# A change to a kernel

A Trainium2 kernel in raw Bass. Each change is traced through the code before it is run; then its result is given, and at the end why.

## The inputs

From the reference program:

~~~python
D_MODEL = 1024
BATCH = 1
SEQ = 256
DEPTH = 2
N_A_LAYERS = max(1, DEPTH // 2)
N_B_LAYERS = DEPTH - N_A_LAYERS
DIFF_HEADS = 8
DIFF_QK_DIM = 64
DIFF_V_DIM = 2 * DIFF_QK_DIM
T5_BUCKETS = 32
T5_MAX_DISTANCE = 128
MLA_HEADS = 16
MLA_QK_NOPE = 128
MLA_QK_ROPE = 64
MLA_V_DIM = 128
MLA_Q_LORA = 512
MLA_KV_LORA = 256
ROPE_BASE = 10000.0
D_FF = 2816
CONV_WIDTH = 3
PLE_DIM = 256
Q_BLOCK = 128
RMS_EPS = 1e-6
NEG_INF = -1e30
POS_OFFSET_MAX = 1024
GRID_W = 64
CTX_LEN = 256
N_MIXERS = 2
HEAD_DIM = 64
NORM_EPS = 1e-6
ATTN_SCALE = HEAD_DIM ** -0.5
A_HEADS = 16
A_KV_HEADS = 4
A_GROUP = A_HEADS // A_KV_HEADS
A_WIDTH = A_HEADS * HEAD_DIM
A_KV_WIDTH = A_KV_HEADS * HEAD_DIM
A_IN = 2 * A_WIDTH + 2 * A_KV_WIDTH
ROPE_THETA = 10000.0
ROPE_AXIS_DIM = HEAD_DIM // 2
ROPE_HALF = ROPE_AXIS_DIM // 2
B_HEADS = 16
B_WIDTH = B_HEADS * HEAD_DIM
B_IN = 4 * B_WIDTH
WIN_R = 8
WIN_C = 16
N_A_LAYERS_2 = (DEPTH + N_MIXERS - 1) // N_MIXERS
N_B_LAYERS_2 = DEPTH // N_MIXERS
def setup_inputs(seed=0):
    out = dict(first_inputs(seed))
    for name, value in second_inputs(seed + 1).items():
        if name != "x":
            out[name + "_2"] = value
    return out
def setup_inputs(seed=0):
    import zlib
    import numpy as np
    out = dict(_drawn_inputs(seed))
    spreads = {}
    factors = {'a_lam_k1': 8.0,
     'a_lam_q2': 8.0,
     'kv_norm': 4.726,
     'ckv_norm': 4.801,
     'k_nope_norm': 8.0,
     'k_pe_norm': 8.0,
     'b_cq_norm': 8.0,
     'b_q_nope_norm': 8.0,
     'b_q_pe_norm': 8.0,
     'ffn_conv_b': 3.682,
     'ple_norm': 6.194,
     'ctx_2': 4.431,
     'norm_g_2': 8.0,
     'b_mod_2': 8.0,
     'a_q_norm_g_2': 8.0,
     'a_k_norm_g_2': 8.0,
     'b_rpb_2': 64.0,
     'final_norm_g_2': 7.911}
    for name, (base, spread) in spreads.items():
        noise = np.random.default_rng([zlib.crc32(name.encode()), seed]).standard_normal(out[name].shape)
        drawn = base * np.exp(spread * noise) if base else spread * noise
        out[name] = __import__('jax').numpy.asarray(drawn.astype(out[name].dtype))
    for name, factor in factors.items():
        out[name] = (out[name] * factor).astype(out[name].dtype)
    return out
~~~

## The kernel

This version passes the check below. Parts that the changes do not touch are left out, as marked.

~~~python
import math
from contextlib import ExitStack
import numpy as np
import concourse.bass as bass
from concourse import mybir
F32 = mybir.dt.float32
F32R = mybir.dt.float32r
BF16 = mybir.dt.bfloat16
I32 = mybir.dt.int32
ACT = mybir.ActivationFunctionType
ALU = mybir.AluOpType
AX = mybir.AxisListType.X
P = 128
T = 256
D = 1024
KD = D // P
FF = 2816
FT = FF // P
PT = 8
PW = PT * P
# ... lines 21 to 25 left out
RMS = 6
PLAIN = 16
CHUNKS = 8
# ... lines 29 to 85 left out
TBLOCKS, TVALS = _b, _v
WIDE = [("q", 0, START["a_q"] + 4), ("q", 1, START["a_q"] + 8), ("kv", 0, START["a_kv"] + 4)]
TDIM = {"dq": 512, "uqp": 64, "uqn": 128, "ukn": 128}
AT_UNITS = {"l0": 16, "l1": 16, "a": 32, "b": 16}
AT_JOBS = {"l0": 8, "l1": 8, "a": 16, "b": 8}
AU0, AJ0 = {}, {}
_u = _j = 0
for _s in ("l0", "l1", "a", "b"):
# ... lines 94 to 96 left out
def attn_units(s):
    out = []
    if s in ("l0", "l1"):
# ... lines 100 to 109 left out
def program(nc, x_tok, wst, wmod, vec, cst, x_t, ctx_t, p_t, pos, pos4, tab, rpb, lam4, grow, y_t):
    with ExitStack() as ctx:
# ... lines 112 to 115 left out
        RAW = sb("RAW", [P, RAWS, PW])
        WH = sb("WH", [P, SPL, PW], F32R)
        WL = sb("WL", [P, SPL, PW], F32R)
# ... lines 119 to 138 left out
        SC = sb("SC", [P, KD, 32])
# ... lines 140 to 188 left out
        RN = mv[:, 6144:12288].rearrange("p (s c) -> p s c", s=RMS)
# ... lines 190 to 211 left out
        QG = {"l0": SM[:, 8:9], "l1n": SM[:, 9:10], "l1p": SM[:, 10:11], "a": SM[:, 11:12]}
        def att(s, j):
            if s == "l0":
                return ATT[:, j % 2, 0:2, :].unsqueeze(1)
            if s == "l1":
# ... lines 217 to 236 left out
        RO = ctx.enter_context(nc.psum_tensor("R", [P, 1024], F32))
        A = [AA[:, 512 * i:512 * i + 512] for i in range(4)]
        R, O = RO[:, 0:512], RO[:, 512:1024]
        ST = [R, O]
# ... lines 241 to 269 left out
        m_zero, m_sil, m_used, m_y, m_tr, m_ok = (sem("m_zero"), sem("m_sil"), sem("m_used"), sem("m_y"), sem("m_tr"),
                                                  sem("m_ok"))
        m_raw = [sem(f"m_raw{i}") for i in range(RMS)]
# ... lines 273 to 284 left out
        for name, m in (("l0", 8), ("l0_o", 8), ("ffn0", 8), ("pg0", 8), ("l1", 16),
# ... lines 286 to 290 left out
        SUMMED = {"ffn0": RSQ, "pg0": RSQ, "l1": RSQ, "ac": ATP, "ffn1": RSQ, "pg1": RSQ, "a": RSQ}
        for name, k in (("l0", 0), ("ffn0", 1), ("pg0", 2), ("l1", 3), ("ac", 5), ("ffn1", 4), ("pg1", 6),
# ... lines 293 to 297 left out
        for name in ("l1", "pg1", "a"):
            SQP[name] = SQP["pg0"]
        SUM0 = {"pg0": 6, "l1": 7, "pg1": 21, "a": 22}
        SQ0 = {"pg0": 0, "l1": 4, "pg1": 8, "a": 12}
# ... lines 302 to 337 left out
        def _(pe):
            mm = nc.tensor.matmul
# ... lines 340 to 342 left out
            def mm3(out, lh, ll, rh, rl, start, stop):
                mm(out, lh, rh, start=start, stop=False, skip_group_check=True)
                mm(out, lh, rl, start=False, stop=False, skip_group_check=True)
                return mm(out, ll, rh, start=False, stop=stop, skip_group_check=True)
# ... lines 347 to 359 left out
            def gemm_unit(u, p, first, kt, x, ncol, width=T, xh=XH, xl=XL, fresh=None, per=1, out=None):
                if out is None:
                    out = bank(u)
                i = first
                for c in range(ncol):
                    for k in range(kt):
                        if i % PT == 0:
                            take(p + i // PT)
                        if c == 0:
                            x_come(fresh, k, kt, per)
                        wh, wl = wtile((p + i // PT) % SPL, i % PT)
# ... lines 371 to 378 left out
                        if i % PT == PT - 1:
                            m.then_inc(w_used, 1)
                        i += 1
            def row_stats(name, out=R, part=None, halves=False):
                n0, m, _ = RSW[name]
                for i in range(m) if part is None else part:
# ... lines 385 to 387 left out
                    for j in range(2):
                        if halves:
                            pe.wait_ge(fin_sq, j + 1)
                        k = mm(out[:, 0:T], ONES, sq[:, j * T:(j + 1) * T],
                               start=(i == 0 and j == 0), stop=(i == m - 1 and j == 1), skip_group_check=True)
                    k.then_inc(row_mm, 1)
            def row_parts(name, late):
                n0, m, _ = RSW[name]
                for i, part in enumerate((0, 3) if late else (3, 0)):
# ... lines 397 to 400 left out
                    for j in range(2):
                        k = mm(R[:, 0:T], ONES, SQP[name][part][:, j * T:(j + 1) * T], start=(i == 0 and j == 0),
                               stop=(i == 1 and j == 1), skip_group_check=True)
# ... lines 404 to 409 left out
            def col_stats(name, out, squares):
                n0, m, _ = RSW[name]
                for i in range(m):
                    pe.wait_ge(row_sq, n0 + i + 1)
                    for j in range(2):
                        for tt in range(2):
                            k = mm(out[:, 2 * tt:2 * tt + 2], squares[i][:, j * T + tt * P:j * T + tt * P + P],
                                   ONES[:, 0:2], start=(i == 0 and j == 0 and tt == 0), stop=(i == m - 1 and j == 1),
                                   skip_group_check=True)
# ... lines 419 to 442 left out
                        midway()
            def token_turn(u):
                for tt in range(2):
                    b = TBLK[u] + tt
                    pe.wait_ge(tm_ap, b + 1)
                    if u:
                        pe.wait_ge(tm_ev, b - 1)
                        pe.wait_ge(tm_xl, min(b - TBLK[0] - 1, 4))
                    for i in range(3 if TOKEN[u][0] == "ckv" else 4):
                        m = nc.tensor.transpose(A[2 + tt][:, i * P:(i + 1) * P], TOK[:, tt, i * P:(i + 1) * P], IDT)
                    m.then_inc(tm_tr, 1)
            fills = [0]
            def modulate(vectors, buf, start, stop):
                for g in range(4):
                    m = mm(O[32 * g:32 * g + 32, :], vectors, RM[:, buf, g, :], start=start, stop=stop, skip_group_check=True)
# ... lines 458 to 473 stand in the diff
                for q in range(4):
                    m = nc.tensor.transpose(dst[:, q * P:(q + 1) * P], YS[:, q * P:(q + 1) * P], IDT)
                m.then_inc(m_tr, 1)
            def rotate(r, rot, src, banks=A):
                if r >= 2:
                    pe.wait_ge(rp_a, r - 1)
                mm(banks[r % 2][:, 0:T], rot, src, start=True, stop=True, skip_group_check=True).then_inc(rp_mm, 1)
            def head_unit(tag, order, width, ready):
                kt = max(k for _, k in order) + 1
                done = 0
                for n, (c, k) in enumerate(order):
                    i = c * kt + k
                    pe.wait_ge(w_hi, START[tag] + i // PT + 1)
                    pe.wait_ge(w_lo, START[tag] + i // PT + 1)
                    ready(k)
                    wh, wl = wtile((START[tag] + i // PT) % SPL, i % PT)
                    dst = A[c][:, 0:width]
                    if width == 2 * T:
                        dst = dst.rearrange("p (a t) -> p a t", a=2)
                        xk, xr = X2H[:, k, :, :], X2L[:, k, :, :]
                    else:
                        xk, xr = XH[:, k, :], XL[:, k, :]
                    m = mm3(dst, wh, wl, xk, xr, k == 0, k == kt - 1)
                    left = [c2 * kt + k2 for c2, k2 in order[n + 1:]] + [len(order)]
                    now = min(left) // PT
                    if now > done:
                        m.then_inc(w_used, now - done)
                        done = now
                    yield
# ... lines 503 to 509 stand in the diff
                    if behind is not None and n > len(units):
                        advance(behind, meanwhile[n - len(units) - 1])
                    if n < len(units):
                        a = AU0[s] + n
# ... lines 514 to 521 stand in the diff
                            a = AU0[s] + n - 2
                            for u, copied in ready:
                                if n - 2 == u:
                                    pe.wait_ge(tm_v, copied)
                            pe.wait_ge(at_p, a + 1)
                            if a >= 1:
                                pe.wait_ge(at_tc, a)
                            for c in range(width):
                                for k in range(nk):
                                    m = nc.tensor.transpose(ST[c][:, k * P:(k + 1) * P],
                                                            PRB[a % 3][:, c, k * P:(k + 1) * P], IDT)
                            m.then_inc(at_t, 1)
                    def values():
                        if n >= 3 and units[n - 3][4]:
                            p, qt, nk, job, last = units[n - 3]
                            pe.wait_ge(at_tc, AU0[s] + n - 2)
                            j = AJ0[s] + job
                            if j >= 2:
                                pe.wait_ge(at_g, j - 1)
                            value(G[j % 2], att(s, j), units[n - 3]).then_inc(at_pv, 1)
                    if s == "a":
                        turn()
                        values()
                    else:
                        values()
                        turn()
            def distances(c):
# ... lines 549 to 557 left out
                near, far = A[2 * (c % 2)], A[2 * (c % 2) + 1]
                for j in range(16):
                    for i in range(3):
                        mm(near[:, 16 * j:16 * j + 16], STEP[c][:, j * T:j * T + P],
                           TABB[:, i, 0:2, :].rearrange("p g h -> p (g h)"), start=(i == 0), stop=(i == 2),
                           skip_group_check=True)
                    for i in range(3):
                        m = mm(far[:, 32 * j:32 * j + 32], STEP[c][:, j * T + P:(j + 1) * T],
                               TABB[:, i, :, :].rearrange("p g h -> p (g h)"), start=(i == 0), stop=(i == 2),
                               skip_group_check=True)
                m.then_inc(t_mm, 1)
            def first_unit(u, at4):
# ... lines 570 to 573 left out
                for k in range(KD):
# ... lines 575 to 577 left out
                    x_come(XS["l0"] if u == 0 else None, k, KD)
# ... lines 579 to 606 left out
            def scores_l0(out, unit):
                h, qt, nk, *_ = unit
                for c in range(2):
                    m = mm(out[c][:, 0:nk * P], QT[64 * c:64 * c + 64, h, qt * P:(qt + 1) * P],
                           KT0[64 * c:64 * c + 64, h, 0:nk * P], start=True, stop=True, skip_group_check=True)
                return m
            def value_l0(out, pt, unit):
                h = unit[0]
                for qt in range(2):
                    for k in range(qt + 1):
                        m = mm(out[:, qt * P:(qt + 1) * P], pt[:, 0, k, qt * P:(qt + 1) * P], V0[:, k, h * P:(h + 1) * P],
                               start=(k == 0), stop=(k == qt), skip_group_check=True)
                return m
            def heads_turn(g):
                for tt in range(2):
                    pe.wait_ge(hn_ok, 2 * g + tt + 1)
                    for i in range(4):
                        m = nc.tensor.transpose(A[2 * g + tt][:, i * P:(i + 1) * P],
                                                OTOK[:, tt, (4 * g + i) * P:(4 * g + i + 1) * P], IDT)
# ... lines 626 to 639 stand in the diff
            turn_modulators(A[0], 1)
            def ffn(layer):
                tag = f"ffn{layer}"
                p0, u0 = START[tag], U0[tag]
                hb = FT * layer
                def hidden(par, pslot, bslot, free, p):
                    pe.wait_ge(bank_free[bslot], free)
                    for c in range(2):
                        take(p + c)
                        for k in range(KD):
                            wh, wl = wtile((pslot + c) % SPL, k)
                            m = mm3(G[bslot][:, c * T:(c + 1) * T], wh, wl, XH[:, k, :], XL[:, k, :],
                                    k == 0, k == KD - 1)
                        m.then_inc(w_used, 1)
                def down(par, pslot, ready, p, first, last):
                    take(p)
                    pe.wait_ge(f_h, ready)
                    for c in range(KD):
                        wh, wl = wtile(pslot % SPL, c)
                        m = mm3(A[c // 2][:, (c % 2) * T:(c % 2 + 1) * T], wh, wl, HH[:, par, :], HL[:, par, :],
                                first and c % 2 == 0, last)
# ... lines 661 to 679 left out
                v0 = CHUNKS // 2 * layer
# ... lines 681 to 700 left out
            def ple(layer):
# ... lines 702 to 708 left out
                for u in range(4):
# ... lines 710 to 713 left out
                    if u == 0:
                        row_parts(b, False)
                        turn_modulators(O, 2 + layer)
            ffn(0)
            ple(0)
            def scores_l1(out, unit):
                p, qt, nk, *_ = unit
                for c in range(2):
                    mm(out[c][:, 0:nk * P], QT[:, 2 * p + c, qt * P:(qt + 1) * P], KN[:, 2 * p + c, 0:nk * P],
                       start=True, stop=False, skip_group_check=True)
                for c in range(2):
                    mm(out[c][:, 0:nk * P], QP[64 * c:64 * c + 64, p, qt * P:(qt + 1) * P],
                       KP[64 * c:64 * c + 64, 0:nk * P], start=False, stop=False, skip_group_check=True)
                for c in range(2):
                    m = mm(out[c][:, qt * P:(qt + 1) * P], IDTB, CAUSALB, start=False, stop=True, skip_group_check=True)
                return m
            def value_l1(out, pt, unit):
                p = unit[0]
                for c in range(2):
                    for k in range(2):
                        hd = 2 * p + c
                        m = mm(out[:, c * T + k * P:(c + 1) * T], VA[:, k, hd * P:(hd + 1) * P], pt[:, c, k, k * P:T],
                               start=(c == 0 and k == 0), stop=(k == 1), skip_group_check=True)
                return m
            for u, (name, g, kt, panels) in enumerate(TOKEN):
                if u == len(TOKEN) - 1:
# ... lines 740 to 742 left out
                    attention("l1", scores_l1, value_l1, last=2)
                if name == "dq":
                    token_unit(u, 0, 512, 2, XS["l1"] - KD)
                    col_stats("l1", R, [RSQ[:, 0, :]])
                elif name == "ckv":
                    evacuated(pe, U0["pg0"] + 2)
                    evacuated(pe, U0["pg0"] + 3)
                    token_unit(u, 8, 320, 3, XS["l1"], lambda: token_turn(0))
                elif name in ("uqp", "uqn"):
                    pe.wait_ge(tm_xl, 2)
                    token_unit(u, 0, 512, 2)
                else:
                    pe.wait_ge(tm_xl, 4)
                    token_unit(u, 4, 512, 2)
                if u >= 2 and TOKEN[u - 1][0] != "ukv":
                    token_turn(u - 1)
                if u == 4:
                    pe.wait_ge(m_ok, 2)
                if 4 <= u <= 8:
                    for r in range(2 * u - 8, min(2 * u - 6, 9)):
                        pe.wait_ge(tm_ev, TBLK[1] + 2 if r == 0 else TBLK[2 + (r - 1) // 4] + 2)
# ... lines 764 to 770 stand in the diff
                gemm_unit(U0["l1_o"] + u, START["l1_o"] + 4 * u, 0, 16, 0, 2)
                if u == 2:
                    row_stats("ac", R[:, T:2 * T])
            ffn(1)
            ple(1)
            def gemm_wide(tag, n, fresh=None, u0=0):
                for u in range(u0, n):
                    gemm_unit(U0[tag] + u, START[tag] + u, 0, KD, 0, 1, 512, X2H, X2L, fresh if u == 0 else None)
                    yield u
            sets = [A, [G[0][:, :], G[1][:, :], R, O], A]
            def context_ahead():
                for k in range(6):
                    p = WIDE[0][2] - 4 + k // 2
                    if k % 2 == 0:
                        take(p)
                    x_come(XS["ac"], k, KD)
# ... lines 787 to 813 left out
            def wide_turn(u):
                n = 2 if WIDE[u][0] == "kv" else 4
                for tt in range(4):
                    pe.wait_ge(tm_ap, TBLOCKS + 4 * u + tt + 1)
                    if n == 2:
                        pe.wait_ge(tm_v, TVALS + tt + 1)
# ... lines 820 to 822 left out
            def wide_rotate(u, banks):
                pe.wait_ge(tm_ev, TBLOCKS + 4 * u + 4)
                for i, bank_of in enumerate(banks):
                    src = Q2[:, 4 * u + i, 0:T] if u < 2 else K2[:, i, 0:T]
                    mm(bank_of[:, 0:T], ROT2, src, start=True, stop=True, skip_group_check=True).then_inc(rp_mm, 1)
# ... lines 828 to 837 left out
            def scores_a(out, unit):
                t, qt, nk, *_ = unit
                k0 = 0 if nk == 4 else T
                for c in range(2):
                    m = mm(out[c][:, 0:nk * P], Q2[64 * c:64 * c + 64, t, qt * P:(qt + 1) * P],
                           K2[64 * c:64 * c + 64, t // 4, k0:512], start=True, stop=True, skip_group_check=True)
                return m
            def value_a(out, pt, unit):
                t, qt, nk, *_ = unit
                for k in range(nk):
                    for c in range(2):
                        kv = 2 * (t // 4) + c
                        m = mm(out[64 * c:64 * c + 64, 0:T], V2[:, k + (0 if nk == 4 else 2), kv * 64:(kv + 1) * 64],
                               pt[:, c, k, :], start=(k == 0), stop=(k == nk - 1), skip_group_check=True)
                return m
            for u in gemm_wide("a_z", 8):
                if u == 1:
                    wide_turn(2)
                elif u == 3:
                    wide_rotate(2, ST)
                elif u == 6:
                    pe.wait_ge(tm_ev, TBLOCKS + 12)
                    pe.wait_ge(rp_ok, RP["a_k"] + 2)
                    attention("a", scores_a, value_a, last=2)
            first_o = head_unit("a_o", [(0, k) for k in range(KD)], 2 * T, lambda k: pe.wait_ge(at_o, 2 * k + 2))
# ... lines 863 to 869 stand in the diff
            def part_o(u, out, x):
                p = START["a_o"] + u
                take(p)
                for k in range(KD):
                    wh, wl = wtile(p % SPL, k)
                    m = mm3(out, wh, wl, XH[:, x + k, :], XL[:, x + k, :], k == 0, k == KD - 1)
                return m
            for u in range(5, 8):
                part_o(u, A[u - 4][:, 0:T], 0).then_inc(ao_x, 1)
                if u == 6:
                    row_stats("b", R, range(0, 2))
            for u in range(5, 8):
                part_o(u, bank(U0["a_o"] + u)[:, T:512], 8).then_inc(w_used, 1)
                if u == 5:
                    row_stats("b", R, range(2, 4))
            for u in range(4):
                gemm_unit(U0["b_q"] + u, START["b_q"] + 2 * u, 0, KD, 0, 2, fresh=XS["b"] if u == 0 else None)
                if u == 0:
                    row_stats("bc", O)
# ... lines 889 to 907 left out
            def scores_b(out, unit):
                t, qt, *_ = unit
                for c in range(2):
                    m = mm(out[c], QB[64 * c:64 * c + 64, t, qt * P:(qt + 1) * P], K2[64 * c:64 * c + 64, t, :],
                           start=True, stop=True, skip_group_check=True)
                return m
            def value_b(out, pt, unit):
                t = unit[0]
                for k in range(4):
                    for c in range(2):
                        hd = 2 * t + c
                        m = mm(out[64 * c:64 * c + 64, 0:T], V2[:, k, hd * 64:(hd + 1) * 64], pt[:, c, k, :],
                               start=(k == 0), stop=(k == 3), skip_group_check=True)
                return m
            def first_scores():
                pe.wait_ge(tm_v, TVALS + 8)
                attention("b", scores_b, value_b, last=2)
            value_unit(0)
            evacuated(pe, U0["b_k"] + 6)
# ... lines 927 to 933 stand in the diff
                row_stats("fin", R, range(u - 1, u))
            for c in range(2):
                p = START["b_o"] + 6 + c
                take(p)
                for j in range(KD):
                    wh, wl = wtile(p % SPL, j)
                    m = mm3(A[2 + c][:, 0:T], wh, wl, XH[:, j, :], XL[:, j, :], j == 0, j == KD - 1)
                m.then_inc(w_used, 1)
                if c == 0:
                    row_stats("fin", R, range(2, 3))
            row_stats("fin", R, range(3, 4), True)
        @block.vector
        def _(dv):
            v = nc.vector
            steps = [0]
# ... lines 949 to 990 left out
            def scaled(s, n):
                units = attn_units(s)
                nk = units[n - 1][2]
# ... lines 994 to 998 left out
                if s == "l0":
# ... lines 1000 to 1008 left out
            def attention(s, bias, take_out=None, first=0, last=None, done=0):
                units = attn_units(s)
                for n in range(first, len(units) + 4 if last is None else last):
                    if n < len(units):
                        a = AU0[s] + n
                        sc = lanes(a, units[n][2])
                        dv.wait_ge(at_s, a + 1)
                        b = bias(sc, units[n])
                        if b is not None:
                            biased[0] += 1
                            b.then_inc(at_b, 1)
                            dv.wait_ge(at_b, biased[0])
                        v.tensor_reduce(small(80, a, 2), sc, AX, ALU.max, negate=True).then_inc(at_mx, 1)
                    if max(1, done + 1) <= n <= len(units):
                        scaled(s, n)
                    if take_out is not None and n >= 4 and units[n - 4][4]:
                        un = units[n - 4]
                        j = AJ0[s] + un[3]
                        dv.wait_ge(at_pv, j + 1)
                        take_out(un, G[j % 2], j)
            def no_bias(sc, un):
                return None
            v.memset(SC[:, :, :], 0.0).then_inc(m_zero, 1)
# ... lines 1032 to 1058 left out
            for name, key, scale in (("aq", "l0", 0.125), ("qnope", "l1n", 192.0 ** -0.5), ("qpe", "l1p", 192.0 ** -0.5),
# ... lines 1060 to 1081 left out
            def masked_biases(c):
                dv.wait_ge(t_mm, c + 1)
                near, far = A[2 * (c % 2)], A[2 * (c % 2) + 1]
                at = slice(16 * c, 16 * c + 16)
                v.tensor_tensor(TBQ[:, 0, :, :, at], near[:, 0:T].rearrange("p (k g h) -> p h g k", g=2, h=8),
                                CAUSAL4[:, 2:4, at].unsqueeze(1).broadcast_to([P, 8, 2, 16]), ALU.add).then_inc(t_near, 1)
                v.tensor_tensor(TBF[:, :, :, at], far[:, :].rearrange("p (k g h) -> p h g k", g=4, h=8),
# ... lines 1089 to 1172 left out
            attention("l0", bias_l0, None, 0, 16)
            heads_summed(0)
            attention("l0", bias_l0, None, 16)
# ... lines 1176 to 1331 left out
            for u, (name, g, kt, panels) in enumerate(TOKEN):
                outs = [G[0][:, :], G[1][:, :]] if u % 2 else A[0:2]
                if u == 0:
                    ahead(START["l1_dq"] + 3)
                    dv.wait_ge(row_rt, RSW["l1"][2] + 1)
                    v.reciprocal(RCOL[:, :], RCOL[:, :]).then_inc(row_ok, 1)
                    dv.wait_ge(row_ok, RSW["l1"][2] + 1)
# ... lines 1339 to 1343 left out
                if u == len(TOKEN) - 1:
                    attention("l1", no_bias, None, 0, 2)
                    scaled("l1", 2)
# ... lines 1347 to 1359 left out
                elif u == 3:
                    modulators(2, O, [(0, 16, 0, 2), (1, 0, 2, 4)])
# ... lines 1362 to 1392 left out
            attention("l1", no_bias, out_l1, 2, 4, 2)
            ahead(START["l1_o"])
            attention("l1", no_bias, out_l1, 4, None, 2)
# ... lines 1396 to 1404 left out
            modulators(3, O, [(1, 8, 0, 4)])
            sets = [A, [G[0][:, :], G[1][:, :], R, O], A]
# ... lines 1407 to 1410 left out
            for u, (name, g, end) in enumerate(WIDE):
# ... lines 1412 to 1420 left out
                def applied(tt):
# ... lines 1422 to 1428 left out
                    if name == "kv":
                        dv.wait_ge(tm_v, TVALS + tt + 1)
# ... lines 1431 to 1447 left out
            attention("a", no_bias, None, 0, 2)
# ... lines 1449 to 1460 left out
            attention("a", no_bias, out_a, 2, None, 2)
# ... lines 1462 to 1518 left out
            attention("b", bias_b, None, 0, 2)
            scaled("b", 2)
            ahead(START["b_v"] + 7)
            attention("b", bias_b, out_b, 2, None, 2)
# ... lines 1523 to 1540 left out
        def _(ac):
# ... lines 1542 to 1556 left out
            def x_high(src, gain, xb, n, ready, free=None, k0=0):
                if free is not None:
                    ac.wait_ge(w_used, free)
                for k in range(k0, n):
                    ready(k)
# ... lines 1562 to 1566 left out
            def attention(s, out=None, first=0, last=None):
                units = attn_units(s)
                width = 1 if s == "l0" else 2
                for n in range(first, len(units) + 4 if last is None else last):
                    if 2 <= n <= len(units) + 1:
                        p, qt, nk, job, last = units[n - 2]
                        a = AU0[s] + n - 2
                        j = AJ0[s] + job
                        ac.wait_ge(at_t, a + 1)
                        if j >= 2:
                            ac.wait_ge(at_pv, j - 1)
                        q = qt % 2
                        act(att(s, j)[:, 0:width, 0:nk, q * P:(q + 1) * P],
                            RO[:, :].rearrange("p (l k q) -> p l k q", l=2, k=4)[:, 0:width, 0:nk, :],
                            ACT.Copy).then_inc(at_tc, 1)
                    if n < len(units):
                        nk = units[n][2]
                        a = AU0[s] + n
                        sc = lanes(a, nk)
                        ac.wait_ge(at_mx, a + 1)
                        if a >= 3:
                            ac.wait_ge(at_t, a - 2)
                        for c in range(2):
                            act(PRB[a % 3][:, c, 0:nk * P], sc[:, c, :], ACT.Exp, bias=small(80 + c, a, 1),
                                accum_out=small(92 + c, a, 1)).then_inc(at_ex, 1)
                    if n == len(units) and s == "a":
                        evacuated(ac, U0["a_z"] + 7)
                        act(Z2[:, 7, :], Z2[:, 7, :], ACT.Silu).then_inc(z_ok, 1)
                    if n == len(units) + (2 if s == "a" else 0):
                        load_table(ACT.Sqrt)
                    if out is not None and n >= 4 and units[n - 4][4]:
                        j = AJ0[s] + units[n - 4][3]
                        ac.wait_ge(at_pv, j + 1)
                        out(units[n - 4], G[j % 2])
            def always(k):
                pass
            def after(tag):
                def ready(k):
                    evacuated(ac, U0[tag] + k // 2)
                return ready
            def updated(base, per=2):
                def ready(k):
                    ac.wait_ge(h_upd, base + k // per + 1)
                return ready
# ... lines 1611 to 1623 left out
            def first_use():
# ... lines 1625 to 1628 left out
                act(SC[:, :, 0:2], V[:, VC["c"]:VC["c"] + 16].rearrange("p (r k) -> p k r", r=2), ACT.Silu).then_inc(m_sil, 1)
                ac.wait_ge(l_dve, 1)
                act(SM[:, 6:8], SM[:, 4:6], ACT.Exp).then_inc(l_exp, 1)
            def first_out(u):
                name, g, end = FIRST[u]
                outs = G if u % 2 == 0 else ST
                for tt in range(2):
                    ac.wait_ge(tm_tr, 2 * u + tt + 1)
                    dst = QT if name == "q" else KT0
                    act(dst[:, 4 * g:4 * g + 4, tt * P:(tt + 1) * P], outs[tt][:, :].rearrange("p (k t) -> p k t", k=4),
                        ACT.Copy, scale=QG["l0"] if name == "q" else col("ak")).then_inc(tm_ev, 1)
# ... lines 1640 to 1677 left out
            def rows_out():
                ac.wait_ge(m_used, PLAIN)
                act(YS, O, ACT.Copy).then_inc(m_y, 1)
# ... lines 1681 to 1688 left out
            attention("l0", out_l0, 0, 18)
            heads_root(0)
            attention("l0", out_l0, 18)
# ... lines 1692 to 1752 left out
            def ple(layer):
# ... lines 1754 to 1758 left out
                after_gate = "a" if layer else "l1"
# ... lines 1760 to 1781 left out
                ac.wait_ge(m_used, PLAIN + CHUNKS * (layer + 1))
                act(YS, O, ACT.Copy).then_inc(m_y, 1)
# ... lines 1784 to 1845 left out
            for u, (name, g, kt, panels) in enumerate(TOKEN):
                outs = ([G[0][:, :], G[1][:, :]] if u % 2 else ST) if name == "ukv" else [G[0][:, :], G[1][:, :]] if u % 2 else A[0:2]
                if u == 0:
                    ahead(START["l1_dq"] + 3)
                    ac.wait_ge(row_mm, RSW["l1"][0] + RSW["l1"][1])
# ... lines 1851 to 1855 left out
                if u == len(TOKEN) - 1:
                    attention("l1", None, 0, 2)
                if u == 0:
                    ac.wait_ge(row_ok, RSW["l1"][2] + 1)
# ... lines 1860 to 1892 left out
            attention("l1", out_l1, 2, 4)
            ahead(START["l1_o"])
            attention("l1", out_l1, 4)
# ... lines 1896 to 1900 left out
            sets = [A, [G[0][:, :], G[1][:, :], R, O], A]
# ... lines 1902 to 1949 left out
            attention("a")
# ... lines 1951 to 1956 left out
            for u in range(4):
                ahead(START["b_q"] + 2 * u + 2)
                if u == 0:
                    root("bc", 1, D, O)
# ... lines 1961 to 1970 left out
            for g in range(2):
                e = START["b_v"] + 4 * g + 4
                if g:
                    attention("b", None, 0, 2)
# ... lines 1975 to 1983 left out
            attention("b", None, 2)
# ... lines 1985 to 2002 left out
        def _(gp):
            g = nc.gpsimd
            def squares(name, src, ready, count=4):
                n0, m, _ = RSW[name]
                for i in range(count):
# ... lines 2008 to 2012 left out
                    ready(i)
# ... lines 2014 to 2020 left out
            def sum_of_squares(name, src, ready):
                total, part = SUMMED[name][:, 0, :], SUMMED[name][:, 1, :]
                gp.wait_ge(row_mm, RSW[name][0])
                for i in range(4):
                    ready(i)
# ... lines 2026 to 2037 left out
            def after(tag):
                def ready(i):
                    evacuated(gp, U0[tag] + i)
                return ready
            def updated(base, per=1):
                def ready(i):
                    gp.wait_ge(h_upd, base + per * (i + 1))
                return ready
# ... lines 2046 to 2054 left out
            def gated(s, place):
                for n in range(AT_JOBS[s]):
# ... lines 2057 to 2061 left out
                    gp.wait_ge(at_oh, AT_JOBS["l1"] + m + 1)
# ... lines 2063 to 2079 left out
                    gp.wait_ge(f_hh, n + 1)
                    g.tensor_tensor(HL[:, b, :], HID[b], HH[:, b, :].bitcast(F32), ALU.subtract).then_inc(f_h, 1)
                hidden(0, hb, None)
                hidden(1, hb + 1, None)
                gathers(layer, 0, 0)
                gathers(layer, 1, 0)
                for j in range(2, 6):
                    hidden(j % 2, hb + j, p0 + 3 * j + 1)
                with gp.Fori(0, GROUPS - 1) as i:
                    for d in range(4):
                        hidden(d % 2, i * 4 + (hb + 6 + d), i * 12 + (p0 + 3 * d + 19))
                        if d % 2:
                            gathers(layer, 2 + d // 2, i)
                for j in range(18, FT):
                    hidden(j % 2, hb + j, p0 + 3 * j + 1)
            def panels(first, end):
# ... lines 2096 to 2102 stand in the diff
                    gp.wait_ge(m_used, used)
                else:
                    gp.wait_ge(m_used, i * 2 + (used + k - 1))
                vectors = SC[:, k, :] if k < 2 else SC[:, bass.ds(i * 2 + k, 1), :].rearrange("p a c -> p (a c)")
                g.tensor_copy(SV[:, k % 2, :], vectors).then_inc(r_vec[k % 2], 1)
                src = wmod[first + k] if k < 2 else wmod[bass.ds(i * 2 + (first + k), 1)].rearrange("a p c -> p (a c)")
                gp.dma_start(RM[:, k % 2, :, :].rearrange("p g c -> p (g c)"), src).then_inc(r_raw[k % 2], 16)
            gp.dma_start(GROW, grow.broadcast_to([P, 768])).then_inc(in_row, 16)
            gp.wait_ge(t_mm, 1)
            panels(0, 2)
            gp.wait_ge(t_mm, 2)
            panels(2, 4)
            gp.wait_ge(bias_ok, 1)
            def head_squares(h):
                gp.wait_ge(at_g, h + 1)
                if h == 4:
                    gp.wait_ge(hn_ss, 1)
                o = OTOK[:, :, h * P:(h + 1) * P]
# ... lines 2121 to 2127 stand in the diff
            sum_of_squares("ffn0", H, after("l0_o"))
            ffn(0)
            sum_of_parts("pg0", 3)
            sum_of_parts("l1", 4)
            gp.wait_ge(r_sin, 2)
            rope(RP["l1_kpe"], KP, CS[:, 0, :])
            for c in range(8):
                rope(RP["l1_uqp"] + c, QP[:, c, :], CS[:, 0, :])
            gp.wait_ge(at_g, AJ0["a"])
            gp.dma_start(CX, ctx_t).then_inc(in_cx, 16)
            gp.wait_ge(in_cx, 16)
            sum_of_squares("ac", CX, always)
            sum_of_squares("ffn1", H, after("l1_o"))
            ffn(1)
            sum_of_parts("pg1", 3)
            sum_of_parts("a", 3)
# ... lines 2144 to 2157 left out
def _tiles(w):
    k, c = w.shape
    return w.reshape(k // P, P, c // P, P).transpose(2, 0, 1, 3).reshape(-1, P, P)
def _value_tiles(w, per):
    k, c = w.shape
    return w.reshape(k // P, P, c // P // per, per, P).transpose(2, 0, 3, 1, 4).reshape(-1, P, P)
def _wide_tiles(w, per):
# ... lines 2165 to 2167 left out
    out[:k // P] = w.reshape(k // P, P, c)
    panel = np.zeros((n, P, PW), w.dtype)
    panel[:, :, :per * c] = out.reshape(n, per, P, c).transpose(0, 2, 1, 3).reshape(n, P, per * c)
    return panel.reshape(n, P, PT, P).transpose(0, 2, 1, 3).reshape(-1, P, P)
def _ffn_tiles(w_in, w_out):
    a = _tiles(w_in[:, :FF]).reshape(FT, KD, P, P)
    g = _tiles(w_in[:, FF:]).reshape(FT, KD, P, P)
    o = w_out.reshape(FT, P, KD, P).transpose(0, 2, 1, 3)
# ... lines 2176 to 2178 left out
    return np.concatenate(out + [o[FT - 2], o[FT - 1]])
def _cols(v):
    return v.reshape(-1, P).T
def _constants():
# ... lines 2183 to 2188 left out
    for name, half, block in (("rot", 32, 64), ("rot2", 16, 32)):
        m = np.zeros((P, P), f)
        for o in range(P):
            if o % block < half:
                m[o + half, o] = -1.0
            else:
                m[o - half, o] = 1.0
# ... lines 2196 to 2216 left out
def _inv_freq():
    f = np.float32
    half = np.exp(f(-math.log(10000.0)) * np.arange(32, dtype=f) * f(2.0 / 64))
    return np.tile(half.astype(f), 4)
def kernel(**inputs):
# ... lines 2222 to 2225 left out
    uq = a["b_w_uq"][0].reshape(512, 16, 192)
    ukv = a["w_ukv"].reshape(256, 16, 256)
# ... lines 2228 to 2230 left out
    perm = np.concatenate([np.arange(64 * h, 64 * h + 64) for h in order])
    w_b = a["b_w_in_2"][0]
    qkv = a["a_w_qkv"][0]
    parts = {
        "l0_q": _value_tiles(qkv[:, :1024], 4), "l0_k": _value_tiles(qkv[:, 1024:2048], 4),
        "l0_v": _value_tiles(qkv[:, 2048:], 4),
        "l0_o": _tiles(a["a_w_o"][0]),
        "l1_dq": _value_tiles(a["b_w_dq"][0], 4), "l1_ckv": _wide_tiles(dkv, 3),
        "l1_uqp": _value_tiles(uq[:, :, 128:].reshape(512, 1024), 4),
        "l1_uqn": _value_tiles(uq[:, :, :128].reshape(512, 2048), 4),
        "l1_kv": np.concatenate([_value_tiles(ukv[:, :, 128 * i:128 * i + 128].reshape(256, 2048), 4) for i in range(2)]),
        "l1_o": _tiles(a["b_w_o"][0]),
        "a_q": _value_tiles(w_a[:, :1024][:, perm], 4), "a_kv": _value_tiles(w_a[:, 1024:1536], 4),
        "a_z": _tiles(w_a[:, 1536:][:, perm]), "a_o": _tiles(a["a_w_out_2"][0][perm]),
        "b_q": _tiles(w_b[:, :1024]), "b_k": _tiles(w_b[:, 1024:2048]), "b_v": _value_tiles(w_b[:, 2048:3072], 4),
        "b_z": _tiles(w_b[:, 3072:]), "b_o": _tiles(a["b_w_out_2"][0]),
    }
    for i in range(2):
        parts[f"ffn{i}"] = _ffn_tiles(a["ffn_w_in"][i], a["ffn_w_out"][i])
        parts[f"pp{i}"] = _tiles(a["ple_w_proj"][i])
        parts[f"pg{i}"] = _tiles(a["ple_w_gate"][i])
    for name, m in STREAM:
        assert len(parts[name]) == m * PT, name
# ... lines 2254 to 2262 stand in the diff
            "ffn1": a["ffn_norm"][1], "ple0": a["ple_norm"][0], "ple1": a["ple_norm"][1], "aq": twice(a["a_q_norm"][0]),
            "ak": twice(a["a_k_norm"][0]), "sub": a["a_sub_norm"][0], "lamv": np.zeros(4 * P, np.float32),
            "ckv": a["ckv_norm"], "knope": a["k_nope_norm"], "kpe": twice(a["k_pe_norm"]), "cq": a["b_cq_norm"][0],
            "qnope": a["b_q_nope_norm"][0], "qpe": twice(a["b_q_pe_norm"][0]), "c": a["c_2"][0], "cc": a["c_ctx_2"],
            "ng0": a["norm_g_2"][0], "ng1": a["norm_g_2"][1], "bm0": a["b_mod_2"][0], "bm1": a["b_mod_2"][1],
            "a2q": twice(a["a_q_norm_g_2"][0]), "a2k": twice(a["a_k_norm_g_2"][0]), "fin": a["final_norm_g_2"],
            "invf": _inv_freq()}
    for i in range(2):
        for j in range(3):
            vecs[f"cw{j}_{i}"] = a["ffn_conv_w"][i][j]
        vecs[f"cb_{i}"] = a["ffn_conv_b"][i]
    vec = np.ascontiguousarray(np.concatenate([_cols(vecs[name]) for name, _ in VCOLS], 1))
    def feature_major(x):
        return np.ascontiguousarray(x.T.reshape(-1, P, x.shape[0]).transpose(1, 0, 2))
    table = a["rel_bias_table"]
    prev = np.concatenate([np.zeros((1, 8), np.float32), table[:-1]])
    own = np.repeat(np.eye(4, dtype=np.float32), 32, axis=0)
    tab = np.concatenate([np.tile(np.concatenate([table, prev, _thresholds()[:, None]], 1), (4, 1)), own], 1)
# ... lines 2281 to 2285 left out
    data = {
        "x_tok": np.ascontiguousarray(a["x"][0].reshape(2, P, D).transpose(1, 0, 2)), "wst": wst, "wmod": wmod, "vec": vec, "cst": _constants(), "x_t": feature_major(a["x"][0]), "ctx_t": feature_major(a["ctx_2"][0]),
        "p_t": np.ascontiguousarray(a["p"][:, 0].transpose(0, 2, 1).reshape(2, 2, P, T).transpose(2, 0, 1, 3)),
        "pos": pos, "pos4": np.repeat(pos.reshape(4, 64), 32, axis=0), "tab": np.ascontiguousarray(tab),
        "rpb": np.ascontiguousarray(win).reshape(64, 16, 7 * 64),
        "lam4": np.concatenate([a["a_lam_q1"], a["a_lam_q2"], a["a_lam_k1"], a["a_lam_k2"]], 1),
        "grow": np.concatenate([a["b_cq_norm"], a["ckv_norm"][None]], 1),
# ... lines 2293 to 2300 left out
    return np.ascontiguousarray(got.transpose(1, 0, 2).reshape(D, T).T)[None]
~~~

## The check

Each version is built for the chip and then run in the instruction-level simulator with its race detector on. The run must end, and the outputs must be finite and agree with the reference within bounds. A version can fail by a data race, a semaphore race, a deadlock, NaN or inf, wrong values, a read of memory that it has not written, or a refusal by the build. The simulator fills memory that was never written with NaN and refuses most reads of bytes that still belong to an earlier tile.

## Change 1, to the kernel above

~~~diff
--- before.py
+++ after.py
@@ -458,16 +458,16 @@
                 m.then_inc(m_used, 1)
             def fill(n):
                 for _ in range(n):
-                    i, k = divmod(fills[0], KD)
-                    if fills[0] == 0:
+                    i = fills[0]
+                    k, half = divmod(i, 2)
+                    if i == 0:
                         pe.wait_ge(m_sil, 1)
-                    if k == 0:
-                        pe.wait_ge(m_raw[i % RMS], 16 * (i // RMS + 1))
-                    g, q = i // 4, i % 4
-                    m = mm(O[32 * g:32 * g + 32, q * P:(q + 1) * P], SC[:, k, :], RN[:, i % RMS, k * P:(k + 1) * P],
-                           start=(k == 0), stop=(k == KD - 1), skip_group_check=True)
-                    if k == KD - 1:
-                        m.then_inc(m_used, 1)
+                    pe.wait_ge(m_raw[i % RMS], 16 * (i // RMS + 1))
+                    for g in range(2):
+                        r = 32 * (2 * half + g)
+                        m = mm(O[r:r + 32, :], SC[:, k, :], RN[:, i % RMS, 512 * g:512 * g + 512],
+                               start=(k == 0), stop=(k == CHUNKS - 1), skip_group_check=True)
+                    m.then_inc(m_used, 1)
                     fills[0] += 1
             def turn_modulators(dst, made):
                 pe.wait_ge(m_y, made)
@@ -503,7 +503,7 @@
             def advance(unit, n):
                 for _ in range(n):
                     next(unit, None)
-            def attention(s, scores, value, filler=0, behind=None, meanwhile=(0, 0), first=0, last=None, ready=()):
+            def attention(s, scores, value, filler=(), behind=None, meanwhile=(0, 0), first=0, last=None, ready=()):
                 units = attn_units(s)
                 width = 1 if s == "l0" else 2
                 for n in range(first, len(units) + 3 if last is None else last):
@@ -514,8 +514,8 @@
                         if a >= 2:
                             pe.wait_ge(at_ex, 2 * (a - 1))
                         scores(A[2 * (a % 2):2 * (a % 2) + 2], units[n]).then_inc(at_s, 1)
-                    if n < len(units) + 2:
-                        fill(filler)
+                    if n in filler:
+                        fill(1)
                     def turn():
                         if 2 <= n <= len(units) + 1:
                             nk = units[n - 2][2]
@@ -626,14 +626,11 @@
                     m.then_inc(hn_tr, 1)
             pe.wait_ge(tm_ev, 8)
             pe.wait_ge(tm_v, 4)
-            fill(12)
+            fill(2)
             pe.wait_ge(bias_ok, 1)
-            attention("l0", scores_l0, value_l0, 5)
-            fill(14)
+            attention("l0", scores_l0, value_l0, range(1, 15))
             heads_turn(0)
-            fill(6)
             heads_turn(1)
-            fill(6)
             for u in range(4):
                 gemm_unit(U0["l0_o"] + u, START["l0_o"] + 2 * u, 0, KD, 8, 2,
                           fresh=[XS["l0_o"] - 4] * 4 + [XS["l0_o"]] * 4 if u == 0 else None)
@@ -764,7 +761,7 @@
                         rotate(r, ROT, KP if r == 0 else QP[:, r - 1, :], ST)
             first_o = head_unit("l1_o", [(0, k) for k in range(14)] + [(1, k) for k in range(8)] + [(0, 14), (0, 15)]
                                 + [(1, k) for k in range(8, 16)], T, lambda k: pe.wait_ge(at_g, AJ0["l1"] + k // 2 + 1))
-            attention("l1", scores_l1, value_l1, 0, first_o, (4, 3), first=2, ready=((1, TVALS),))
+            attention("l1", scores_l1, value_l1, (), first_o, (4, 3), first=2, ready=((1, TVALS),))
             advance(first_o, 32)
             pe.wait_ge(at_g, AJ0["a"])
             for u in range(1, 4):
@@ -863,7 +860,7 @@
             attention("a", scores_a, value_a, first=2, last=4)
             evacuated(pe, U0["a_z"] + 6)
             evacuated(pe, U0["a_z"] + 7)
-            attention("a", scores_a, value_a, 0, first_o, (2, 2), first=4)
+            attention("a", scores_a, value_a, (), first_o, (2, 2), first=4)
             advance(first_o, KD)
             for u in gemm_wide("a_o", 5, None, 1):
                 pass
@@ -927,7 +924,7 @@
             evacuated(pe, U0["b_k"] + 7)
             value_unit(1, first_scores)
             first_o = head_unit("b_o", [(c, k) for c in range(2) for k in range(7)] + [(0, 7), (1, 7)], T, lambda k: pe.wait_ge(at_o, AT_JOBS["a"] + k + 1))
-            attention("b", scores_b, value_b, 0, first_o, (6, 3), first=2, ready=((0, TVALS + 10), (1, TVALS + 12)))
+            attention("b", scores_b, value_b, (), first_o, (6, 3), first=2, ready=((0, TVALS + 10), (1, TVALS + 12)))
             advance(first_o, 2 * KD)
             for u in range(1, 3):
                 gemm_unit(U0["b_o"] + u, START["b_o"] + 2 * u, 0, KD, 0, 2)
@@ -2096,7 +2093,7 @@
                 for i in range(first, end):
                     if i >= RMS:
                         gp.wait_ge(m_used, i - RMS + 1)
-                    gp.dma_start(RN[:, i % RMS, :], wmod[i // 2].rearrange("p (h c) -> (p h) c", h=2)[P * (i % 2):P * (i % 2) + P, :]).then_inc(m_raw[i % RMS], 16)
+                    gp.dma_start(RN[:, i % RMS, :], wmod[i // 2][:, PW * (i % 2):PW * (i % 2) + PW]).then_inc(m_raw[i % RMS], 16)
             def gathers(layer, k, i):
                 first, used = CHUNKS * (layer + 1), PLAIN + CHUNKS * layer
                 if k < 2:
@@ -2121,7 +2118,7 @@
                 g.tensor_tensor(HRS[:, :, (h % 4) * P:(h % 4 + 1) * P], o, o, ALU.mult).then_inc(hn_sq, 1)
             nextp = 4
             for h in range(8):
-                upto = min(PLAIN, 6 + (10 * h + 35) // 8)
+                upto = min(PLAIN, 8 + 2 * h)
                 panels(nextp, upto)
                 nextp = upto
                 head_squares(h)
@@ -2254,9 +2251,7 @@
     wst = np.concatenate([parts[name] for name, _ in STREAM]).reshape(NPAN, PT, P, P).transpose(0, 2, 1, 3)
     wst = np.ascontiguousarray(wst).reshape(NPAN, P, PW)
     wmod = np.concatenate([a["w_mod_2"][i] for i in range(2)], 1)
-    near = _tiles(wmod[:, :PLAIN * P]).reshape(PLAIN, PT, P, P).transpose(0, 2, 1, 3).reshape(CHUNKS, P, 2 * PW)
-    far = wmod[:, PLAIN * P:].reshape(KD, P, 2, 2 * PW).transpose(2, 0, 1, 3).reshape(2 * CHUNKS, P, 2 * PW)
-    wmod = np.ascontiguousarray(np.concatenate([near, far]))
+    wmod = np.ascontiguousarray(wmod.reshape(KD, P, 3, 2 * PW).transpose(2, 0, 1, 3)).reshape(3 * KD, P, 2 * PW)
     def twice(x):
         return np.concatenate([x, x])
     vecs = {"attn0": a["attn_norm"][0], "attn1": a["attn_norm"][1], "kvn": a["kv_norm"], "ffn0": a["ffn_norm"][0],
~~~

### Trace

1. Hunks in order.
- `fill`: the unit becomes one RN panel. Two matmuls [128,32]x[128,512] go into O rows r..r+31, with one `m_used` increment per panel. It touches O, SC, RN and `m_raw`.
- `attention` signature: `filler` becomes a container, tested by `n in filler`.
- The `attention` body: `fill(1)` when listed.
- l0 call: `fill(2)`, then `range(1, 15)`; `fill(14)` and both `fill(6)` are removed.
- l1, a and b calls: 0 becomes `()`.
- `panels`: the DMA source is now `wmod[i // 2][:, PW*(i%2):...]`.
- `upto = min(PLAIN, 8 + 2 * h)`.
- Host: `wmod` layout for the first 8 chunks.

2. Host layout. Two `w_mod_2` matrices are joined to width 6144, as the old 2048 + 2·2048 split implies. `reshape(KD, P, 3, 2 * PW).transpose(2, 0, 1, 3)` gives (3, 8, 128, 2048), then 24 chunks of [128, 2048]. Chunk 8·s+k holds rows 128k.. and columns 2048s... The old `far` was columns 2048.. as (2, 8, 128, 2048), so chunks 8..23 are byte-identical to before, and `gathers` with `first = CHUNKS * (layer + 1)` reads the same data. Chunks 0..7 now hold k = 0..7 of columns 0..2047. The total size is 8+16 = 24 chunks as before, so the tensor shape stands.

3. DMA shapes. The source is `wmod[i // 2]` [128,2048], sliced to [128,1024]; the destination is `RN[:, i % RMS, :]`, [128,1024] from (12288-6144)/6. For i=0: chunk 0, columns 0..1023. For i=7: chunk 3, columns 1024..2047. For i=15: chunk 7, columns 1024..2047. All in bounds, and `i` is a Python integer here.

4. Do the values land where the reader expects? Old: panel i was output column tile i, at g=i//4, q=i%4, so column C sat in quadrant C//512 at column C%512. New: column = 1024·half + 512·g + c, row r = 32(2·half+g), so the quadrant is again C//512. Contraction index k=i//2 pairs `SC[:, k, :]` with weight rows 128k... Trips: i=0 writes rows 0 and 32, start; i=1 writes rows 64 and 96, start; i=8 (k=4) adds to rows 0 and 32; i=15 (k=7) adds to 64 and 96 with stop. The layout read by `act(YS, O, ACT.Copy)` is unchanged, and every row is written because M=32 per quadrant.

5. Operand legality. Output [32,512] fp32 is 2 KiB, one bank; O is `RO[:, 512:1024]`, exactly the second bank. Starts 0/32/64/96 are legal column tiles. The moving operand has 512 columns, the maximum. `modulate` uses the same form.

6. The accumulation groups now stay open through most of l0 attention. Can anything clear or overwrite their bits? The Trainium skill's PSUM page says a first matmul clears the whole bank over the quadrants it writes. Here four groups use four different quadrants, so k=0 of half 1 does not touch quadrants 0 and 1. Other PE work in between: scores go to `A[2 * (a % 2):...]`; `turn` writes `ST[c]` with `for c in range(width)` and width 1 for l0, so only R, the other bank; values go to `G[j % 2]`; `heads_turn` goes to A. Nothing touches O.

7. PSUM collision on O by another engine? ACT's evacuation takes `[:, 0:width, 0:nk, :]` with width 1, hence R only. Earlier readers of O include `first_out` with odd u (`outs = ... ST`); `pe.wait_ge(tm_ev, 8)` and `tm_v, 4` still stand before the first fill. The later reader waits `ac.wait_ge(m_used, PLAIN)`.

8. Count of fills: `fill(2)` plus n=1..14 gives 16, against PLAIN=16. The l0 loop runs n=0..18, so all 14 trips occur. `m_used` ends at 16, and the later `PLAIN + CHUNKS...` thresholds hold. Before, 16 increments came from 128 matmuls (12 + 18·5 + 14 + 6 + 6 = 128), so the totals agree.

9. Slot reuse. Panel i≥6 waits `m_used >= i-5`, meaning fill i-6 is done. The increment sits on the second of its two matmuls, and the skill's tensor page says matmuls complete in program order, so both reads are over. `m_raw[i % RMS]` waits 16(i//6+1): slot 3 sees 16, 32, 48 for i=3, 9, 15. The DMA of i+6 is issued only after PE has passed the wait for i, so no two fills of one semaphore are in flight together.

10. Is there a cycle between GpSimd panels and PE? PE's trip n uses panel n+1. GpSimd loads 0..3 before `bias_ok`; the PE fills before that wait need only panels 0 and 1, issued by `panels(0, 2)`, as the old `fill(12)` did. Panels 2 and 3 wait `t_mm` 2; the `distances` calls are in left-out lines, but PE needs panel 2 only past `bias_ok`, and the old n=0 trip needed it too.
 h=0: panels 4..7, the last two waiting `m_used` 1 and 2, met by `fill(2)`. Then `head_squares(0)` waits `at_g` 1.

11. Suppose job h is units 2h, 2h+1 (the printed 16 units and 8 jobs fit; `attn_units` is partly left out). Its value matmul is PE trip 2h+4; ACT takes it out in its trip 2h+5, after its `at_t` wait for PE's turn in trip 2h+5. In that trip the fill of panel 2h+6 comes before the turn. Panels loaded before `head_squares(h)` reach 2h+7. So h=0: needs 6, has 7; h=3: needs 12, has 13. Each panel also waits for fill 2h+1 at most, done at PE trip 2h. No cycle.

12. At h=4 there is `gp.wait_ge(hn_ss, 1)`, produced by `heads_summed(0)`, which DVE reaches after its n=15, which needs PE n=15. PE trip 14 needs panel 15. `upto` at h=4 is min(16, 16) = 16, and `panels(nextp, upto)` precedes `head_squares(4)`. So panel 15 is issued before the blocking wait. For h=5..7 the range is (16,16), empty.

13. Do removed fills take an ordering with them? Their only waits were `m_sil` and `m_raw`; `m_sil` remains at i == 0 and covers all later reads of SC. `heads_turn` into A still waits `hn_ok`, and the last score reads are covered by `at_p` at trip 17. The l0_o units still follow every fill.

14. `n in filler`: the default `()` and the three `()` calls are legal; printed calls without the argument use the default.

15. Weighing: layout, counts, slots and the panel schedule all agree. The riskiest new access is the accumulation held open in O across most of the attention, closed by `for c in range(width)` with width 1. Next is panel 15 before the `hn_ss` wait, closed by `8 + 2 * h` = 16 at h=4. The forecast is a pass.

Verdict before the run: it passes the check (chance of passing: 95 in 100).

### Result

The version passed the check. It also gave the right result on a Trainium2 chip.

## Why change 1 passed

A near version deadlocked:

~~~text
DeadlockException: Deadlock detected!
simulate(): machine quiescent with 26 timeline(s) still parked — deadlock:
  core 0 I-1084: parked on SemWait { wait: SyncWait { sync_type: semaphore, id: 203, ant_name: Some("m_raw3"), wait_mode: sem_ge_imm, wait_value: Some(48), wait_reg: None }, receive_overhead_ns: 29 }
  core 0 I-11728: parked on SemWait { wait: SyncWait { sync_type: semaphore, id: 158, ant_name: Some("at_t"), wait_mode: sem_ge_imm, wait_value: Some(13), wait_reg: None }, receive_overhead_ns: 4 }
[cut]
~~~

From that version to this one:

~~~diff
--- before.py
+++ after.py
@@ -2119,5 +2119,5 @@
             nextp = 4
             for h in range(8):
-                upto = min(PLAIN, 7 + 2 * h)
+                upto = min(PLAIN, 8 + 2 * h)
                 panels(nextp, upto)
                 nextp = upto
~~~

The place most easily broken is the GpSimd panel schedule around `gp.wait_ge(hn_ss, 1)` at `h == 4`. `range(1, 15)` makes PE trip n fill panel n+1, so trip 14 needs panel 15.

In this version `min(PLAIN, 8 + 2 * h)` is 16 at h=4. `panels(nextp, upto)` therefore issues panel 15 before `head_squares(4)` can block. Its own wait is `m_used` 10, met by PE trip 8.

In the near version `7 + 2 * h` is 15 at h=4, so panel 15 waits for h=5, behind the `hn_ss` wait. Panel 15 uses `m_raw[3]` at 48, exactly the parked `m_raw3` with value 48. Likely the other parked wait is ACT's trip 14, `at_t` 13: PE turns unit 12 in trip 14, after `fill(1)`.

By its printed place, `heads_summed(0)` follows DVE trips 0 to 15, which need PE trip 15; that it increments `hn_ss` stands in left-out lines. The cycle is PE on panel 15, GpSimd on `hn_ss`, DVE on PE. The rule comes from the code, and the message agrees: a load must precede on its queue any wait that depends on its consumer having used that load.

The trace in hindsight. The forecast was right. Step 12 decided it: it named panel 15, PE trip 14 and `hn_ss`, and found 16 at h=4, the very margin the near run lacks. Step 11's counts recompute: at h=0 it needs panel 6 and has 7, at h=3 it needs 12 and has 13. Step 8's 128 and 16 hold too. 

Step 11 assumed the job pairing, step 12 took the producer of `hn_ss` from left-out lines, and step 10 left the `distances` calls open. Steps 6 and 7 could not see every user of O. The simulator run settles these doubts for the simulator; for the chip only the right result there speaks.

To carry over. When a change alters which loop trip consumes which prefetched panel, find each wait on the loading queue that depends on a later trip of the consumer, and check that every panel needed up to that trip is issued before it.
